# A change to a kernel

A Trainium2 kernel in Tile. Each change is traced through the code before it is run; then its result is given, and at the end why.

## The inputs

From the reference program:

~~~python
D_MODEL = 2048
BATCH = 1
SEQ = 128
DEPTH = 2
DEC_BATCH = 1
DEC_SEQ = 128
PAST_LEN = 128
GRID_W = 64
CHUNK = 128
QBLOCK = 128
A_WIDTH = 1024
A_GROUPS = 8
A_GDIM = A_WIDTH // A_GROUPS
NA_HEADS = 16
NA_HEAD_DIM = 64
NA_WIDTH = NA_HEADS * NA_HEAD_DIM
NA_KH_MAX = 8
NA_KW = 16
D_FF = 4 * D_MODEL
ROPE_THETA = 10000.0
EPS = 1e-6
N_MOD = 6
IN_COLS = 2 * A_WIDTH + 3 * NA_WIDTH + 2 * D_MODEL
SPLITS = [int(s) for s in np.cumsum([A_WIDTH, A_WIDTH, NA_WIDTH, NA_WIDTH, NA_WIDTH, D_MODEL])]
kernel_name = 'hybrid_gmlp_natten_prefix_diffusion_step'
_first_inputs = setup_inputs
_narrow_inputs = setup_inputs
~~~

The reference program's inputs, by name, type and shape:

~~~text
x_prompt: float32 [1, 128, 2048]
x_sample: float32 [1, 128, 2048]
cache_ctx_k: float32 [1, 2, 16, 128, 64]
cache_ctx_v: float32 [1, 2, 16, 128, 64]
c: float32 [1, 2048]
c_ctx: float32 [2048]
w_mod: float32 [2, 2048, 12288]
b_mod: float32 [2, 12288]
g_pre_mix: float32 [2, 2048]
g_post_mix: float32 [2, 2048]
g_pre_ffn: float32 [2, 2048]
g_post_ffn: float32 [2, 2048]
w_in: float32 [2, 2048, 9216]
sgu_ln_g: float32 [2, 1024]
sgu_ln_b: float32 [2, 1024]
sgu_w: float32 [2, 8, 128, 128]
sgu_b: float32 [2, 8, 128]
na_rpb: float32 [2, 16, 15, 31]
w_pa: float32 [2, 1024, 2048]
w_pb: float32 [2, 1024, 2048]
w_out: float32 [2, 2048, 2048]
w_ff1: float32 [2, 2048, 8192]
w_ff2: float32 [2, 8192, 2048]
~~~

## The kernel

This version passes the check below. Parts that the changes do not touch are left out, as marked.

~~~python
import numpy as np
import concourse.bass as bass
import concourse.tile as tile
from concourse import mybir
from concourse.masks import make_identity
F32 = mybir.dt.float32
BF16 = mybir.dt.bfloat16
F32R = mybir.dt.float32r
U8 = mybir.dt.uint8
AF = mybir.ActivationFunctionType
OP = mybir.AluOpType
AX = mybir.AxisListType
D = 2048
T = 256
DEPTH = 2
EPS = 1e-6
NEG = -3.0e38
# ... lines 18 to 25 stand in the diff
for _l in range(DEPTH):
    for _ms in ((1, 0), (2,), (4, 3), (5,)):
        MOD_QUADS += [(_l, _m, _q) for _q in range(4) for _m in _ms]
BG_LIMIT = 5.0
# ... lines 30 to 56 stand in the diff
        self.after = 0
class Group:
    __slots__ = ("n", "tok", "rhs", "post", "ps", "part", "acc")
    def __init__(self, n, rhs, post, tok=False):
        self.n, self.rhs, self.post, self.tok = n, rhs, post, tok
        self.ps = self.acc = None
        self.part = False
def _metered(load, key, fn, fixed, per_k):
    def call(out, *a, **k):
        n = 1
        for d in out.shape[1:]:
            n *= d
        load[key] += fixed + per_k * n / 1000.0
        return fn(out, *a, **k)
    return call
class _Meter:
    def __init__(self, load, eng):
        self.load, self.eng = load, eng
    def __getattr__(self, name):
        fast = name in ("tensor_scalar", "tensor_copy")
        return _metered(self.load, "dve", getattr(self.eng, name), 0.08, 0.55 if fast else 1.05)
def body(tc, io):
# ... lines 79 to 99 stand in the diff
        return tinyp.tile([128, 16], F32, tag="tiny", name="tiny")[:, :n]
    def aux():
        return psa.tile([128, 512], F32, tag="aux", name="aux")
    def v4(t, n=4):
        return t.rearrange("p (b t) -> p b t", b=n)
    def f(t):
        return t.bitcast(F32)
    load = dict(dve=0.0, act=0.0)
    act = _metered(load, "act", nc.scalar.activation, 0.2, 0.83)
    dve = _Meter(load, nc.vector)
    tt = dve.tensor_tensor
    X = {}
    def load_x(src):
        for c in range(4):
            X[c] = v4(u4())
            nc.sync.dma_start(X[c], src[:, 4 * c:4 * c + 4, :])
# ... lines 116 to 126 left out
    sbc = cst.tile([128, 2, D], F32, name="sbc")
    c2 = sbc[:, 0, :32]
    nc.sync.dma_start(c2, io["c2"].rearrange("g (p f) -> (g p) f", f=32))
    act(c2, c2, AF.Silu)
    ident = cst.tile([128, 128], F32, name="ident")
    make_identity(nc, ident)
    ones = cst.tile([128, 128], F32, name="ones")
    dve.memset(ones, 1.0)
    epsb = cst.tile([128, 1], F32, name="epsb")
    dve.memset(epsb, EPS)
    neg = cst.tile([128, 1], F32, name="neg")
    dve.memset(neg, NEG)
# ... lines 139 to 144 stand in the diff
        return mv[:, l, m, kt, g:g + 1]
    def derive(l, m, k0, nk):
        ready.update((l, m, k) for k in range(k0, k0 + nk))
        d = mv[:, l, m, k0:k0 + nk, :]
        if m in (1, 4):
            g = gv[:, l, 0 if m == 1 else 2, k0:k0 + nk]
            dve.scalar_tensor_tensor(d, d, 1.0, g[:, :, None].to_broadcast([128, nk, 2]), op0=OP.add, op1=OP.mult)
        elif m in (2, 5):
            g = gv[:, l, 1 if m == 2 else 3, k0:k0 + nk]
            tt(d, d, g[:, :, None].to_broadcast([128, nk, 2]), op=OP.mult)
    def mod_dot(job):
        l, m, q, k = job.mod
        if k == 0:
            modacc[l, m] = tiny(16).rearrange("p (k h g) -> p k h g", k=4, h=2)
        part = modacc[l, m]
        for g in range(2):
            dve.scalar_tensor_tensor(job.raw if g else junk, job.raw, 1.0,
                                     sbc[:, g, 1024 * (k % 2):1024 * (k % 2) + 1024], op0=OP.mult, op1=OP.mult,
                                     accum_out=part[:, k // 2, k % 2, g:g + 1])
# ... lines 164 to 169 left out
    bg, bgm = [], []
    def pump(queue):
        if queue:
            try:
                next(queue[0])
            except StopIteration:
                queue.pop(0)
    def drain(queue):
        while queue:
            pump(queue)
# ... lines 180 to 182 left out
        for _ in range(FIN_LAG):
# ... lines 184 to 192 left out
        tt(d, d, bm, op=OP.add)
        derive(l, m, k0, nb)
    def mod_mm(job):
# ... lines 196 to 200 left out
        r = v4(job.raw, nk)
# ... lines 202 to 204 left out
                             start=kt < 4, stop=kt > 11, skip_group_check=True, tile_position=(0, 32 * c))
        if k0 + nk == 16:
            bgm.append(mod_fin(l, m, 4 * q + (2 * (k // 4) if job.fine else 0), nb, p))
    def mod_jobs(n):
        l, m, q = MOD_QUADS[n]
        return [Job(io["wm"][8 * n + k], mod=(l, m, q, k), fine=n < 2) for k in range(8)]
    def pair():
        return u4(F32R).rearrange("p (k h t) -> p k h t", k=2, h=2)
# ... lines 213 to 224 stand in the diff
    def spread(r):
        o = aux()
# ... lines 227 to 238 stand in the diff
        if first:
            tt(acc, s[:, 0, :], s[:, 1, :], op=OP.add)
        else:
            tt(s[:, 0, :], s[:, 0, :], s[:, 1, :], op=OP.add)
            tt(acc, acc, s[:, 0, :], op=OP.add)
    def h_part(todo, tiles, r2, l, ma, mb, c, steps, flush):
        def finish():
            t, hl, s, u = todo.pop(0)
            tt(hl[:, u, 1, :], t[:, s, :], f(hl[:, u, 0, :]), op=OP.subtract)
        t, hls = tiles
        for b0, n in steps:
            s = slice(b0, b0 + n)
            if r2 is not None:
                tt(t[:, s, :], X[c][:, s, :], r2[:, None, :T].to_broadcast([128, n, T]), op=OP.mult)
            for b in range(b0, b0 + n):
                for g in range(2):
                    w = t[:, b, 128 * g:128 * g + 128]
                    sc, sh = mat(l, ma, 4 * c + b, g), mat(l, mb, 4 * c + b, g)
                    if g == 0 or n == 1:
                        dve.tensor_scalar(w, w, sc, sh, op0=OP.mult, op1=OP.add)
                    else:
                        act(w, w, AF.Identity, scale=sc, bias=sh)
            hl, u = hls[b0 // 2], slice(b0 % 2, b0 % 2 + n)
            act(hl[:, u, 0, :], t[:, s, :], AF.Copy)
            todo.append((t, hl, s, u))
            if len(todo) > 1:
# ... lines 265 to 286 stand in the diff
        wh, wl = job.parts
        n = (2 if job.kh < 2 else 4) if G.part else 2 * G.n
        for j in range(2):
            kt = 2 * job.kh + j
# ... lines 291 to 297 stand in the diff
                    nc.tensor.matmul(o, hh, wl[:, j, :], start=False, stop=False)
                    nc.tensor.matmul(o, lo, wh[:, j, :], start=False, stop=last)
            else:
                hh, lo = hl[:, 0, :], hl[:, 1, :]
                for b in range(4):
                    o = G.ps[:, T * b:T * b + T]
                    s = slice(128 * b, 128 * b + 128)
                    kw = dict(skip_group_check=True)
                    nc.tensor.matmul(o, wh[:, j, s], hh, start=first and b % 2 == 0, stop=False, **kw)
                    nc.tensor.matmul(o, wh[:, j, s], lo, start=False, stop=False, **kw)
                    nc.tensor.matmul(o, wl[:, j, s], hh, start=False, stop=last, **kw)
    def gtiles(src, G):
        return [Job(src[k], G, k) for k in range(G.n)]
    def mixing(l, hs):
        S = {}
        st = S.setdefault
        pre, seq = [], []
        def open_layer():
            S["wsT"] = u4()
            nc.sync.dma_start(S["wsT"], io["wsT"][l])
            for n in ("lng", "lnb", "bs"):
                t = u4()
# ... lines 320 to 329 stand in the diff
            def post(ps):
                t = u4()
                act(t, ps, AF.Gelu_apprx_tanh)
                st("u", []).append(t)
                if a == 0:
                    open_layer()
                else:
                    bg.append(sgu())
            return post
# ... lines 339 to 385 left out
        def rope(ap):
            sh = v4(s2())
# ... lines 388 to 392 left out
        def post_q(a):
            def post(ps):
                t = u4()
                act(t, ps, AF.Copy, scale=0.125)
                st("q", []).append(v4(t))
                bg.append(rope(v4(t)[:, :, 128:]))
            return post
        def post_k(a):
            def post(ps):
                p = v4(ps)
                if a == 0:
                    S["kp"] = u4()
                t = v4(u4())
                nc.sync.dma_start(t[:, :, 128:], io["ckT"][l][:, 4 * a:4 * a + 4, :])
                act(t[:, :, :128], p[:, :, 128:], AF.Copy)
                act(v4(S["kp"], 8)[:, 4 * a:4 * a + 4, :], p[:, :, :128], AF.Copy)
                st("kx", []).append(t)
                bg.append(rope(t[:, :, :128]))
                if a == 1:
# ... lines 412 to 418 stand in the diff
                    S["cv"] = u4()
                    nc.sync.dma_start(S["cv"], io["cv"][l])
                for g in range(2):
                    act(S["v"][g][:, 512 * a:512 * a + 512], ps[:, 512 * g:512 * g + 512], AF.Copy)
                if a == 1:
                    nc.sync.dma_start(io["state_v"][l], S["v"][0])
                    bg.append(attention())
            return post
        def load_bias(t):
            b = s2()
            nc.sync.dma_start(b, io["bias"][l, t])
            S["bias", t] = b
        def attention():
            yb = [pair() for _ in range(4)]
            for t in range(4):
                a, b0 = t // 2, (2 * t) % 4
                sc = [aux(), aux()]
                q, kx = S["q"][a], S["kx"][a]
                for b in range(2):
                    for s in range(2):
                        rows = slice(64 * s, 64 * s + 64)
# ... lines 440 to 487 left out
            for t in range(2):
                sc = [aux(), aux()]
                kp = v4(S["kp"], 8)
                for b in range(4):
                    for s in range(2):
                        rows = slice(64 * s, 64 * s + 64)
# ... lines 494 to 502 left out
                for s in range(2):
                    for b in range(4):
                        i = 4 * s + b
                        act(p8[:, i, :], sc[s][:, 128 * b:128 * b + 128], AF.Exp, bias=mx[:, i:i + 1], scale=1.0,
                            accum_out=sm[:, i:i + 1])
# ... lines 508 to 528 left out
                for e in range(2):
                    act(yb[2 * t + e][:, :, 0, :128], v4(o)[:, 2 * e:2 * e + 2, :], AF.Copy)
                yield
                for e in range(2):
                    y = yb[2 * t + e]
                    tt(y[:, :, 1, :128], v4(o)[:, 2 * e:2 * e + 2, :], f(y[:, :, 0, :128]), op=OP.subtract)
            for n in ("q", "kx", "kp", "v", "cv"):
                del S[n]
            S["ybv"] += yb
        m, mg = {}, []
        def until(key):
            def go():
                while not S[key]:
# ... lines 542 to 560 stand in the diff
            return post
        def merge(t, ma):
            tt(t, t, ma, op=OP.add)
            yield
            yield
            for e in range(2):
                o = aux()
                for b in range(2):
                    for g in range(2):
                        c = 512 * g + 256 * e + 128 * b
                        nc.tensor.transpose(o[:, T * b + 128 * g:T * b + 128 * g + 128], t[:, c:c + 128], ident)
                hl = pair()
                act(hl[:, :, 0, :], v4(o, 2), AF.Copy, scale=0.5)
                yield
                yield
                dve.scalar_tensor_tensor(hl[:, :, 1, :], v4(o, 2), 0.5, f(hl[:, :, 0, :]), op0=OP.mult, op1=OP.subtract)
                mg.append(hl)
        def merged(n):
            def go():
# ... lines 580 to 591 stand in the diff
        fi = lambda n, post: gtiles(wi[l, n], Group(8, hs, post))
        for a in range(2):
            seq.append(gi(2 + a, post_av(a)))
        for a in range(2):
            seq.append(fi(a, post_au(a)))
        for a in range(2):
            seq.append(fi(4 + a, post_q(a)))
        for a in range(2):
            seq.append(fi(6 + a, post_k(a)))
        for a in range(2):
            seq.append(gi(8 + a, post_v(a)))
        for j in range(4):
            seq.append(gi(10 + j, post_gate("sg")))
            if j == 0:
                seq.append(until("yav"))
            seq.append(gtiles(io["pa"][l, j], Group(4, S["yav"], post_pa(j), True)))
        for j in range(4):
            seq.append(gi(14 + j, post_gate("sg")))
            if j == 0:
# ... lines 611 to 655 stand in the diff
                act(t, ps, AF.Relu)
                act(t, t, AF.Square)
                for h in range(2):
# ... lines 659 to 741 stand in the diff
        r = []
        for k in range(modi[0], modi[0] + n):
            r += [(j, MOD_ON_PE[k]) for j in mod_jobs(k)]
        modi[0] += n
        mods.extend(r)
        mloads.extend(j for j, _ in r)
        return r
    def lay(seq):
        for s in seq:
            if not isinstance(s, list):
# ... lines 752 to 759 stand in the diff
            pace(halves, k)
        return go
    def pace(halves, k):
        P["t0"], P["m0"] = P["t"], P["md"]
        P["ml"] = MOD_LIMIT[k]
        P["rate"] = (P["end"] - P["md"]) / (halves * PACE[k])
    def need(n):
        def go():
            while P["md"] < 8 * n:
                advance()
# ... lines 770 to 780 stand in the diff
        nc.sync.dma_start(ropec, io["rope"])
        start["m"] = u4()[:, :128]
        nc.sync.dma_start(start["m"], io["cmask"])
        nc.sync.dma_start(sd.rearrange("g (p f) -> (g p) f", f=32), c2)
    def start_mask():
        dve.tensor_copy(cmask, start["m"])
    start = {}
    def start_norm():
        acc = s2()[:, :T]
        for c in range(4):
            sq = u4()
# ... lines 792 to 802 left out
    def start_h(c, steps=((0, 1), (1, 1), (2, 2))):
        def go():
            drain(bgm)
            if steps[0][0] == 0:
                start["t"] = X[c], [pair(), pair()]
                hs[0].extend(start["t"][1])
            if P["cap"] == 0:
                P["cap"] = 1
                advance()
            h_part([], start["t"], None, 0, 1, 0, c, steps, True)
            P["cap"] = SPLIT_BUFS if c == 3 else START_SPLIT
# ... lines 814 to 817 left out
    def spread_s(force=False):
        while P["s"] and (force or P["t"] >= P["s0"]):
            g, k = P["s"].pop(0)
            nc.sync.dma_start(sbc[:, g, k], sd[g:g + 1, k].to_broadcast([128, 1024]))
            P["s0"] += S_STEP
    seqs = [mixing(0, hs[0]), ffn(0, hs[1]), mixing(1, hs[2]), ffn(1, hs[3])]
    lead = seqs[0][0][:LEAD]
    for gt in lead:
        gt[0].group.part = True
    def more(i, n, nxt):
        items.append(n)
        mloads.extend(j for j, _ in nxt[:n])
# ... lines 830 to 836 stand in the diff
    mloads[:] = [j for j, _ in nxt[:8]]
    nxt = nxt[8:]
    load_x(io["xT"])
    items += [4, start_norm, lambda: drain(bgm), 4, start_h(0, ((0, 1), (1, 1))), lambda: scale_x(1, 2, 3)]
    for i, gt in enumerate(lead):
        if i == LEAD - 1:
            items.append(start_h(0, ((2, 2),)))
        lead_job(gt[0])
        more(i, FINE_MODS[i], nxt)
    for q in range(4):
        for i, gt in enumerate(lead):
            if i == LEAD - 1 and q < 3:
                items.append(start_h(q + 1))
            for j in gt[2 * q:2 * q + 2] if q else gt[1:2]:
                lead_job(j)
            if i == 4 and q < 2:
                items.append(start_mask if q else start_rest)
            if q < 3:
                if i == 0:
                    nxt = take_quads(2)
# ... lines 857 to 917 stand in the diff
            if P["ns"] < P["nl"] and P["sp"] < P["cap"]:
                split(loads[P["ns"]])
                P["ns"] += 1
                P["sp"] += 1
                P["live"] -= 1
                moved = True
            if not moved:
                return
    def one_mod():
        j, on_pe = mods[P["md"]]
        if not on_pe:
# ... lines 929 to 955 stand in the diff
                    if load["dve"] < P["ml"]:
                        one_mod()
# ... lines 958 to 978 stand in the diff
def _tiles(w):
    n, g = w.shape[-2] // 256, w.shape[-1] // 512
    w = w.reshape(w.shape[:-2] + (n, 2, 128, g, 512))
    w = np.moveaxis(w, -2, -5)
    w = np.swapaxes(w, -3, -2)
    return np.ascontiguousarray(w).reshape(w.shape[:-2] + (1024,))
def _layout(I):
    f32 = np.float32
# ... lines 987 to 992 stand in the diff
    A["bmod"] = I["b_mod"].reshape(L, 6, 16, 128).transpose(3, 0, 1, 2)
    A["gv"] = np.stack([I["g_pre_mix"], I["g_post_mix"], I["g_pre_ffn"], I["g_post_ffn"]], axis=1).reshape(
        L, 4, 16, 128).transpose(3, 0, 1, 2)
    A["wi"] = _tiles(I["w_in"])
    A["pa"] = _tiles(I["w_pa"])
    A["pb"] = _tiles(I["w_pb"])
    A["wo"] = _tiles(I["w_out"])
    A["f1"] = _tiles(I["w_ff1"])
    A["f2"] = _tiles(I["w_ff2"])
    pe = _tiles(I["w_mod"]).reshape(L, 6, 4, 8, 128, 1024)
    fine = I["w_mod"][0][:, :2 * D].reshape(4, 4, 128, 2, 8, 256)[:, :, :, :, :2]
    fine = fine.transpose(3, 4, 0, 2, 1, 5).reshape(2, 8, 128, 1024)
# ... lines 1005 to 1017 left out
    cols = np.arange(64)
    cidx = np.clip(cols[None, :] - cols[:, None] + 15, 0, 30)
    rows = np.arange(2)
    ridx = rows[None, :] - rows[:, None] + 7
    bias = I["na_rpb"][:, :, ridx[:, None, :, None], cidx[None, :, None, :]]
    bias = bias.reshape(L, 4, 2, 2, 128, 128).transpose(0, 1, 4, 3, 2, 5)
# ... lines 1024 to 1026 left out
    A["cmask"] = np.tile(~ok, (2, 2)).astype(f32)
# ... lines 1028 to 1036 left out
        rope[p, 1] = np.sin(ang.astype(np.float64)) * (-1.0 if d % 32 < 16 else 1.0)
    A["rope"] = rope
    return {k: np.ascontiguousarray(v) for k, v in A.items()}
def kernel(**inputs):
    import concourse.bacc as bacc
    from concourse.bass_utils import run_bass_kernel_spmd
    arrays = _layout({k: np.asarray(v) for k, v in inputs.items()})
    nc = bacc.Bacc("TRN2", target_bir_lowering=False, num_devices=1)
# ... lines 1045 to 1056 stand in the diff
            np.ascontiguousarray(sk), np.ascontiguousarray(sv))
~~~

## The check

Each version is built for the chip and then run in the instruction-level simulator with its race detector on. The run must end, and the outputs must be finite and agree with the reference within bounds. A version can fail by a data race, a semaphore race, a deadlock, NaN or inf, wrong values, a read of memory that it has not written, or a refusal by the build. The simulator fills memory that was never written with NaN and refuses most reads of bytes that still belong to an earlier tile. Tile gives a tile its slot at its first write; tiles of one tag take their slots in the order in which the code first writes them, while other ready work may be reordered; a deadlock over slots is found when the kernel is built. The race detector takes semaphore waits and drains, with what follows from them, as order. Queue order serves between TensorE's matmuls and transposes, except in the row-tile case below; on another engine it does not order a compute instruction's write after an earlier compute instruction's read, whatever the distance. It also counts as data races, when nothing orders them, two engines on one PSUM bank and 32-partition quadrant, reads included; two matmuls from different row tiles of one tiling mode into one bank and quadrant; and two Pool instructions in which different Q7 cores both read or both write the same 16 partitions, the cores being counted from each operand's start partition. A wait on an engine's compute instruction covers its earlier compute instructions. Most reads of SBUF or PSUM bytes last written under another tensor's name are refused, padding included.

## Change 1, to the kernel above

~~~diff
--- before.py
+++ after.py
@@ -18,8 +18,9 @@
 RAW_BUFS = 6
 MOD_BUFS = 4
 SPLIT_BUFS = 4
-U4_BUFS = 25
-S2_BUFS = 5
+HELD = 8
+BUFS = 42
+S2_BUFS = 6
 LEAD = 7
 START_MODS = [2, 2, 2, 2, 4, 4, 0]
 MOD_QUADS = []
@@ -30,27 +31,20 @@
 MOD_LIMIT = [2.0, 2.0, 2.0, 2.0]
 START_SPLIT = 3
 FINE_MODS = [0, 4, 4, 0, 0, 0, 0]
-ENDS = [18, 30, 42, 48]
-PE_QUADS = set(range(11)) | {18, 19, 30, 31, 42, 43}
+ENDS = [20, 34, 44, 48]
+PE_QUADS = set(range(11)) | {18, 19}
 FIN_LAG = 4
 MOD_AGE = 4
 START_BUFS = 6
 PACE = [0.6, 0.92, 0.92, 0.92]
 S_START = 60
 S_STEP = 4
-X_STEPS = [[(0, 4)], [(0, 4)], [(0, 4)], [(0, 2), (2, 4)]]
-HOLD = 1
-H_STEPS = [3, 0, 0, 1]
-H_FLUSH = (2, 3)
-H_DRAIN = (2, 3)
-X_BUFS = 6
-X_LEAD = 16
-FILLS = [2, 2, 4, 2, 0, 0, 2, 2, 2]
 MOD_ON_PE = [n in PE_QUADS for n in range(48)]
 LAST = [11, 4, 11, 4]
+CHAIN_AT = (0, 1, 3, 4, 5, 6, 7, 8, 9, 10, 11, 12)
 SWAP16 = [i ^ 16 for i in range(32)]
 class Job:
-    __slots__ = ("src", "raw", "group", "kh", "parts", "mod", "fine", "after", "extra")
+    __slots__ = ("src", "raw", "group", "kh", "parts", "mod", "fine", "after")
     def __init__(self, src, group=None, kh=0, mod=None, fine=False):
         self.src, self.group, self.kh, self.mod, self.fine = src, group, kh, mod, fine
         self.raw = self.parts = None
@@ -79,21 +73,18 @@
     nc = tc.nc
     pools = [
         tc.tile_pool(name="const", bufs=1),
-        tc.tile_pool(name="raw", bufs=RAW_BUFS),
-        tc.tile_pool(name="mraw", bufs=MOD_BUFS),
-        tc.tile_pool(name="spl", bufs=SPLIT_BUFS),
-        tc.tile_pool(name="u4", bufs=U4_BUFS),
+        tc.tile_pool(name="u4", bufs=BUFS),
         tc.tile_pool(name="s2", bufs=S2_BUFS),
-        tc.tile_pool(name="tiny", bufs=12),
+        tc.tile_pool(name="tiny", bufs=16),
         tc.tile_pool(name="psm", bufs=2, space=bass.MemoryType.PSUM),
         tc.tile_pool(name="psa", bufs=4, space=bass.MemoryType.PSUM),
         tc.tile_pool(name="psd", bufs=1, space=bass.MemoryType.DRAM),
     ]
-    cst, rawp, mrawp, splp, u4p, s2p, tinyp, psm, psa, psd = [p.__enter__() for p in pools]
+    cst, u4p, s2p, tinyp, psm, psa, psd = [p.__enter__() for p in pools]
     ms = tc.manual_schedule()
     ms.__enter__()
-    def u4(dt=F32):
-        return u4p.tile([128, 1024], dt, tag="u4", name="u4")
+    def u4(dt=F32, name="u4"):
+        return u4p.tile([128, 1024], dt, tag="u4", name=name)
     def s2(dt=F32):
         return s2p.tile([128, 512], dt, tag="s2", name="s2")
     def tiny(n):
@@ -139,6 +130,8 @@
     sd = psd.tile([2, D], F32, name="sd")
     mv = cst.tile([128, DEPTH, 6, 16, 2], F32, name="mv")
     junk = cst.tile([128, 1024], BF16, name="junk")
+    dump = cst.tile([128, 512], BF16, name="dump")
+    gd = psd.tile([DEPTH, 2, 2, D], F32, name="gd")
     ready = set()
     def mat(l, m, kt, g):
         assert (l, m, kt) in ready
@@ -213,12 +206,8 @@
     def hi_lo(t, hl):
         act(hl[:, :, 0, :], t, AF.Copy)
         tt(hl[:, :, 1, :], t, f(hl[:, :, 0, :]), op=OP.subtract)
-    def ones_sum(o, t, first, last):
-        n = t.shape[1]
-        for b in range(n):
-            nc.tensor.matmul(o[:, :T], ones, t[:, b, :], start=first and b == 0, stop=last and b == n - 1)
     def rms_cols(src):
-        r = tiny(2)
+        r = tiny(src.shape[1])
         act(r, src, AF.Sqrt, bias=epsb, scale=1.0 / D)
         dve.reciprocal(r, r)
         return r
@@ -227,12 +216,6 @@
         for g in range(2):
             nc.tensor.transpose(o[:, 128 * g:128 * g + 128], r[:, g:g + 1].to_broadcast([128, 128]), ident)
         return o
-    def rms_diag(o):
-        d = tiny(2)
-        for g in range(2):
-            dve.scalar_tensor_tensor(junk[:, :128], o[:, 128 * g:128 * g + 128], 1.0, ident, op0=OP.mult, op1=OP.mult,
-                                     accum_out=d[:, g:g + 1])
-        return rms_cols(d)
     def fold(acc, sq, first):
         s = v4(sq)
         tt(s[:, 0:2, :], s[:, 0:2, :], s[:, 2:4, :], op=OP.add)
@@ -265,22 +248,13 @@
                 finish()
         while flush and todo:
             finish()
-    def h_steps(hs, r2, l, ma, mb):
-        todo = []
-        for c in range(4):
-            t, hls = v4(u4()), [pair(), pair()]
-            hs.extend(hls)
-            h_part(todo, (t, hls), r2, l, ma, mb, c, ((0, 1), (1, 1), (2, 2)) if c == 0 else ((0, 2), (2, 2)),
-                   c in H_FLUSH)
-            yield
     def split(job):
-        wh = splp.tile([128, 2, 512], F32R, tag="wh", name="wh")
-        wl = splp.tile([128, 2, 512], F32R, tag="wl", name="wl")
+        wh, wl = v4(u4(F32R, "wh"), 2), v4(u4(F32R, "wl"), 2)
         r = v4(job.raw, 2)
         act(wh, r, AF.Copy)
         tt(wl, r, f(wh), op=OP.subtract)
         job.parts = (wh, wl)
-    def mm_half(job):
+    def mm_half(job, gs=(0, 1)):
         G = job.group
         if G.ps is None:
             G.ps = psm.tile([128, 1024], F32, tag="mm", name="mm")
@@ -291,7 +265,7 @@
             hl = G.rhs[kt // 2][:, kt % 2]
             first, last = kt % n == 0, kt % n == n - 1
             if G.tok:
-                for g in range(2):
+                for g in gs:
                     o = G.ps[:, 512 * g:512 * g + 512]
                     hh, lo = (hl[:, h, 128 * g:128 * g + 128] for h in range(2))
                     nc.tensor.matmul(o, hh, wh[:, j, :], start=first, stop=False)
@@ -320,10 +294,10 @@
                 nc.sync.dma_start(t, io[n][l:l + 1, :].to_broadcast([128, 1024]))
                 S[n] = t
         def post_av(a):
-            def post(ps):
-                if a == 0:
+            def post(ps, gs):
+                if a == 0 and gs[0] == 0:
                     S["av"] = [u4(), u4()]
-                for g in range(2):
+                for g in gs:
                     act(S["av"][g][:, 512 * a:512 * a + 512], ps[:, 512 * g:512 * g + 512], AF.Gelu_apprx_tanh)
             return post
         def post_au(a):
@@ -412,7 +386,7 @@
                     nc.sync.dma_start(io["state_k"][l], S["kp"])
             return post
         def post_v(a):
-            def post(ps):
+            def post(ps, gs):
                 if a == 0:
                     S["v"] = [u4(), u4()]
                     load_bias(0)
@@ -542,19 +516,19 @@
                     pump(bg)
             return go
         def post_gate(key):
-            def post(ps):
+            def post(ps, gs):
                 t = u4()
                 act(t, ps, AF.Tanh, scale=0.5)
                 S[key] = t
             return post
         def post_pa(j):
-            def post(ps):
+            def post(ps, gs):
                 t = S.pop("sg")
                 dve.scalar_tensor_tensor(t, t, 1.0, ps, op0=OP.add, op1=OP.mult)
                 m[j] = t
             return post
         def post_pb(j):
-            def post(ps):
+            def post(ps, gs):
                 t = S.pop("sg")
                 dve.scalar_tensor_tensor(t, t, 1.0, ps, op0=OP.add, op1=OP.mult)
                 bg.append(merge(t, m.pop(j)))
@@ -580,12 +554,13 @@
                 while len(mg) < n:
                     pump(bg)
             return go
-        Y = {"y": [], "acc": None}
+        Y = new_out(l, 2)
         def post_out(o):
-            def post(ps):
+            def post(ps, gs):
                 if o == 0:
-                    load_x(io["xT"] if l == 0 else xd)
-                out_stats(Y, ps, o, l, 2)
+                    load_rows(io["x"] if l == 0 else xd)
+                for g in gs:
+                    out_stats(Y, ps[:, 512 * g:512 * g + 512], o, g)
             return post
         wi = io["wi"]
         gi = lambda n, post: gtiles(wi[l, n], Group(8, hs, post, True))
@@ -611,45 +586,43 @@
                 seq.append(until("ybv"))
             seq.append(gtiles(io["pb"][l, j], Group(4, S["ybv"], post_pb(j), True)))
         for o in range(4):
-            jobs = gtiles(io["wo"][l, o], Group(8, mg, post_out(o)))
+            jobs = gtiles(io["wo"][l, o], Group(8, mg, post_out(o), True))
             if o == 0:
                 for k in range(4):
                     seq += [merged(2 * k + 2), jobs[2 * k:2 * k + 2]]
             else:
                 seq.append(jobs)
         return seq, Y
-    def out_stats(Y, src, o, l, m, plus=None):
-        if o == 0:
-            Y["acc"] = s2()[:, :T]
-            act(tiny(1), epsb, AF.Sqrt)
-        sq = u4()
-        if o < 3:
-            if plus is not None:
-                tt(src, src, plus, op=OP.add)
-            act(sq, src, AF.Square)
-            fold(Y["acc"], sq, o == 0)
-        else:
-            ends = [slice(0, 512), slice(512, 1024)]
-            if plus is not None:
-                for e in ends:
-                    tt(src[:, e], src[:, e], plus[:, e], op=OP.add)
-            for e in ends:
-                act(sq[:, e], src[:, e], AF.Square)
-            for e in range(2):
-                s = v4(sq)[:, 2 * e:2 * e + 2, :]
-                tt(s[:, 0, :], s[:, 0, :], s[:, 1, :], op=OP.add)
-                tt(Y["acc"], Y["acc"], s[:, 0, :], op=OP.add)
-        if len(Y["y"]) <= o:
-            Y["y"].append(u4())
-        y = v4(Y["y"][o])
-        s = v4(src)
-        for b in range(4):
-            for g in range(2):
-                w = slice(128 * g, 128 * g + 128)
-                act(y[:, b, w], s[:, b, w], AF.Copy, scale=mat(l, m, 4 * o + b, g))
+    def new_out(l, m):
+        return {"l": l, "m": m, "st": [tiny(4) for _ in range(2)]}
+    def load_rows(src):
+        for o in range(4):
+            X[o] = v4(u4(), 2)
+            nc.sync.dma_start(X[o], src[:, o])
+    def load_gate(Y):
+        def go():
+            l, m = Y["l"], Y["m"]
+            o = aux()
+            nc.tensor.transpose(o[:32, :128], mv[:, l, m].rearrange("p k g -> p (k g)"), ident)
+            t = s2()[:32, :128]
+            act(t, o[:32, :128], AF.Copy)
+            d = gd[l, m // 3]
+            nc.sync.dma_start(d.rearrange("g (k p) -> k g p", p=128), t)
+            Y["y"] = []
+            for k in range(4):
+                y = v4(u4(), 2)
+                Y["y"].append(y)
+                for g in range(2):
+                    nc.sync.dma_start(y[:, g, :], d[g:g + 1, 512 * k:512 * k + 512].to_broadcast([128, 512]))
+        return go
+    def out_stats(Y, src, o, g):
+        act(dump, src, AF.Square, accum_out=Y["st"][g][:, o:o + 1])
+        y = Y["y"][o][:, g, :]
+        tt(y, src, y, op=OP.mult)
     def ffn(l, hs):
         seq = []
-        Y = {"y": [], "acc": None}
+        Y = new_out(l, 5)
+        acc = []
         def post_ff1(hid):
             def post(ps):
                 t = u4()
@@ -659,83 +632,101 @@
                     hid.append(pair())
                     hi_lo(v4(t)[:, 2 * h:2 * h + 2, :], hid[-1])
             return post
+        def post_ff1_rows(hid):
+            def turn(t, g):
+                yield
+                o = aux()
+                for b in range(4):
+                    nc.tensor.transpose(o[:, 128 * b:128 * b + 128], t[:, 128 * b:128 * b + 128], ident)
+                w = slice(128 * g, 128 * g + 128)
+                for e in range(2):
+                    act(hid[e][:, :, 0, w], v4(o)[:, 2 * e:2 * e + 2, :], AF.Copy)
+                yield
+                for e in range(2):
+                    tt(hid[e][:, :, 1, w], v4(o)[:, 2 * e:2 * e + 2, :], f(hid[e][:, :, 0, w]), op=OP.subtract)
+            def post(ps, gs):
+                for g in gs:
+                    if g == 0:
+                        hid.extend([pair(), pair()])
+                    t = s2()
+                    act(t, ps[:, 512 * g:512 * g + 512], AF.Relu)
+                    act(t, t, AF.Square)
+                    bg.append(turn(t, g))
+            return post
         def post_ff2(c, o):
-            def post(ps):
+            def post(ps, gs):
                 if c == 0:
-                    t = u4()
-                    act(t, ps, AF.Copy)
-                    Y["y"].append(t)
+                    acc.append(u4())
+                    act(acc[o], ps, AF.Copy)
                 elif c < 3:
-                    t = Y["y"][o]
-                    tt(t, t, ps, op=OP.add)
+                    tt(acc[o], acc[o], ps, op=OP.add)
                 else:
-                    out_stats(Y, Y["y"][o], o, l, 5, ps)
+                    for g in gs:
+                        w = slice(512 * g, 512 * g + 512)
+                        tt(acc[o][:, w], acc[o][:, w], ps[:, w], op=OP.add)
+                        out_stats(Y, acc[o][:, w], o, g)
             return post
         for c in range(4):
             hid = []
             for o in range(4):
-                seq.append(gtiles(io["f1"][l, 4 * c + o], Group(8, hs, post_ff1(hid))))
+                rows = c == o == 0
+                seq.append(gtiles(io["f1"][l, 4 * c + o],
+                                  Group(8, hs, (post_ff1_rows if rows else post_ff1)(hid), rows)))
             for o in range(4):
-                seq.append(gtiles(io["f2"][l, o, 8 * c:8 * c + 8], Group(8, hid, post_ff2(c, o))))
+                seq.append(gtiles(io["f2"][l, o, 8 * c:8 * c + 8], Group(8, hid, post_ff2(c, o), True)))
         return seq, Y
-    def boundary(Y, hs, nxt, spill=None):
-        B = {}
-        def fill(k):
-            for _ in range(FILLS[k] if nxt and k < len(FILLS) else 0):
-                advance()
-                one_mod()
-                if P["md"] % 8 == 0:
-                    next(bgm[-1], None)
-        def s1():
-            fill(0)
-            o = aux()
-            for g in range(2):
-                nc.tensor.matmul(o[:, 2 * g:2 * g + 2], Y["acc"][:, 128 * g:128 * g + 128], ones[:, 0:2],
-                                 start=True, stop=True)
-            fill(1)
-            B["r"] = spread(rms_cols(o[:, 0:4:2]))
-            fill(2)
-        def s2_():
-            o = B["r"]
-            for c in range(4):
-                y = v4(Y["y"][c])
-                xc = X[c]
-                sq = v4(u4()) if nxt else None
-                for b0, b1 in X_STEPS[c]:
-                    b = slice(b0, b1)
-                    tt(y[:, b, :], y[:, b, :], o[:, None, :T].to_broadcast([128, b1 - b0, T]), op=OP.mult)
-                    tt(xc[:, b, :], xc[:, b, :], y[:, b, :], op=OP.add)
-                    if nxt is None:
-                        nc.sync.dma_start(io["yT"][:, 4 * c + b0:4 * c + b1, :], xc[:, b, :])
-                        continue
-                    act(sq[:, b, :], xc[:, b, :], AF.Square)
-                    if c == b0 == 0:
-                        B["o"] = aux()
-                    ones_sum(B["o"], sq[:, b, :], c == b0 == 0, c == 3 and b1 == 4)
-                if spill is not None:
-                    nc.sync.dma_start(spill[:, 4 * c:4 * c + 4, :], xc)
-                if nxt is not None:
-                    fill(3 + c)
-        def s3():
-            cols = rms_diag(B["o"])
-            fill(7)
-            r2 = spread(cols)
-            fill(8)
-            B["h"] = h_steps(hs, r2, *nxt)
-            steps(H_STEPS[0])()
-            P["hold"] = False
-        def steps(n):
-            def go():
-                for _ in range(n):
-                    if B.setdefault("n", 0) in H_DRAIN:
-                        drain(bgm)
-                    B["n"] += 1
-                    next(B["h"])
-                fill(8 + B["n"])
-            return go
+    def chain(Y, hs, nxt, spill, g):
+        def rms(st):
+            s = tiny(1)
+            dve.tensor_reduce(s, st, axis=AX.X, op=OP.add)
+            return rms_cols(s)
+        r = rms(Y["st"][g])
+        yield
+        st = tiny(4)
+        for o in range(4):
+            x = X[o][:, g, :]
+            dve.scalar_tensor_tensor(x, Y["y"][o][:, g, :], r, x, op0=OP.mult, op1=OP.add)
+            if nxt is None:
+                nc.sync.dma_start(io["y"][:, o, g], x)
+                continue
+            act(dump, x, AF.Square, accum_out=st[:, o:o + 1])
+            if spill is not None:
+                nc.sync.dma_start(spill[:, o, g], x)
         if nxt is None:
-            return [s1, s2_]
-        return [s1, s2_, s3], steps
+            return
+        yield
+        r2 = rms(st)
+        yield
+        ln, ma, mb = nxt
+        w = slice(128 * g, 128 * g + 128)
+        def low(o, t):
+            for e in range(2):
+                hl = hs[2 * o + e]
+                tt(hl[:, :, 1, w], t[:, 2 * e:2 * e + 2, :], f(hl[:, :, 0, w]), op=OP.subtract)
+        t = None
+        for o in range(4):
+            xr = s2()
+            dve.tensor_scalar(xr, X[o][:, g, :], r2, None, op0=OP.mult)
+            if t is not None:
+                low(o - 1, t)
+            yield
+            if g == 0:
+                hs.extend([pair(), pair()])
+            ps = aux()
+            for b in range(4):
+                nc.tensor.transpose(ps[:, 128 * b:128 * b + 128], xr[:, 128 * b:128 * b + 128], ident)
+            t = v4(s2())
+            for b in range(4):
+                sc, sh = mat(ln, ma, 4 * o + b, g), mat(ln, mb, 4 * o + b, g)
+                src = v4(ps)[:, b, :]
+                if b % 2 == 0:
+                    dve.tensor_scalar(t[:, b, :], src, sc, sh, op0=OP.mult, op1=OP.add)
+                else:
+                    act(t[:, b, :], src, AF.Identity, scale=sc, bias=sh)
+            for e in range(2):
+                act(hs[2 * o + e][:, :, 0, w], t[:, 2 * e:2 * e + 2, :], AF.Copy)
+            yield
+        low(3, t)
     modi = [0]
     items, loads, mloads, mods = [], [], [], []
     def take_quads(n):
@@ -752,8 +743,15 @@
                 items.append(s)
                 continue
             for j in s:
-                items.append(j)
+                items.append((j, (0, 1), True))
                 loads.append(j)
+    def lay_halves(jobs, nows=None):
+        for g in range(2):
+            for k, j in enumerate(jobs):
+                if nows is not None:
+                    items.append(nows(8 * g + k))
+                items.append((j, (g,), g == 1))
+        loads.extend(jobs)
     def to_end(n, halves, k):
         def go():
             P["end"] = 8 * n
@@ -770,11 +768,17 @@
                 one_mod()
             drain(bgm)
         return go
-    def hold():
-        P["hold"] = True
-    def extra(n):
+    def cap(n):
         def go():
-            P["xb"] = n
+            P["cap"] = n
+        return go
+    chains = [[], []]
+    def step(g, n, *args):
+        def go():
+            if n == 0:
+                chains[g].append(chain(*args, g))
+            if n in CHAIN_AT and chains[g]:
+                pump(chains[g])
         return go
     hs = [[] for _ in range(2 * DEPTH)]
     def start_rest():
@@ -830,7 +834,7 @@
         del nxt[:n]
     def lead_job(j):
         j.after = len(mloads)
-        items.append(j)
+        items.append((j, (0, 1), True))
         loads.append(j)
     first = take_quads(2)
     mods[:] = nxt = [first[8 * m + 4 * c + k] for c in range(2) for m in range(2) for k in range(4)]
@@ -857,61 +861,47 @@
                     del mloads[-16:]
                 more(i, START_MODS[i], nxt)
     items.append(load_s)
-    xd = psd.tile([128, 16, T], F32, name="xd")
+    xd = psd.tile([128, 4, 2, 512], F32, name="xd")
     take_quads(len(MOD_QUADS) - 8)
     lay(seqs[0][0][LEAD:-LAST[0]])
-    items.append(need(12))
-    lay(seqs[0][0][-LAST[0]:])
-    items.insert(len(items) - HOLD, hold)
-    items.insert(len(items) - X_LEAD, extra(X_BUFS))
     for i in range(1, 5):
-        Y = seqs[i - 1][1]
+        seq, Y = seqs[i - 1]
+        items += [need((12, 24, 36, 48)[i - 1]), load_gate(Y)]
+        lay(seq[-LAST[i - 1]:-1])
+        items.insert(len(items) - 8, cap(HELD))
+        items.append(need(ENDS[i - 1]))
+        args = (Y, hs[i], (i // 2, 1, 0) if i % 2 == 0 else (i // 2, 4, 3), xd if i == 2 else None) if i < 4 else (
+            Y, None, None, None)
+        first = (lambda a: lambda p: (lambda: step(0, p - 8, *a)()))(args)
+        lay_halves(seq[-1], first)
         if i == 4:
-            items += boundary(Y, None, None)
+            items += [step(1, p, *args) for p in range(2)]
             break
-        nxt = (i // 2, 1, 0) if i % 2 == 0 else (i // 2, 4, 3)
-        items.append(need(ENDS[i - 1]))
-        chain, steps = boundary(Y, hs[i], nxt, xd if i == 2 else None)
-        items += chain
-        items.append(extra(0))
-        items.append(to_end(ENDS[i], 8 * (26 if i == 2 else 32), i))
-        first = seqs[i][0][0]
-        for j, n in zip(first, H_STEPS[1:]):
-            lay([[j]])
-            items.append(steps(n))
-        lay([first[len(H_STEPS) - 1:]])
+        def second(p, a=args):
+            def go():
+                step(0, p + 8, *a)()
+                step(1, p, *a)()
+            return go
+        lay_halves(seqs[i][0][0], second)
+        items.append(cap(SPLIT_BUFS))
+        items.append(to_end(ENDS[i], 8 * (24 if i == 2 else 30), i))
         lay(seqs[i][0][1:-LAST[i]])
-        items.append(need((0, 24, 36, 48)[i]))
-        lay(seqs[i][0][-LAST[i]:])
-        if i < 3:
-            items.insert(len(items) - HOLD, hold)
-            items.insert(len(items) - X_LEAD, extra(X_BUFS))
-    P = dict(nl=0, nm=0, ns=0, live=0, mlive=0, xlive=0, sp=0, cap=0, md=0, t=0, free=False, hold=False, xb=0, ml=0.0, t0=0, m0=0, rate=0.0, s0=S_START,
+    P = dict(nl=0, nm=0, ns=0, live=0, mlive=0, sp=0, cap=0, md=0, t=0, free=False, ml=0.0, t0=0, m0=0, rate=0.0, s0=S_START,
              s=[(g, slice(k, k + 1024)) for g in range(2) for k in (0, 1024)], end=8 * ENDS[0])
-    def fetch(j, pool, tag):
-        j.raw = pool.tile([128, 1024], F32, tag=tag, name=tag)
+    def fetch(j, name):
+        j.raw = u4(name=name)
         j.after = P["t"]
         nc.sync.dma_start(j.raw, j.src)
     def advance():
         while True:
             moved = False
-            if P["nm"] < len(mloads) and (P["mlive"] < MOD_BUFS or P["xlive"] < (START_BUFS if P["nm"] < 64 else P["xb"])):
-                j = mloads[P["nm"]]
-                j.extra = P["mlive"] >= MOD_BUFS
-                if j.extra:
-                    fetch(j, u4p, "u4")
-                    P["xlive"] += 1
-                else:
-                    fetch(j, mrawp, "mraw")
-                    P["mlive"] += 1
+            if P["nm"] < len(mloads) and P["mlive"] < MOD_BUFS + (START_BUFS if P["nm"] < 64 else 0):
+                fetch(mloads[P["nm"]], "mraw")
+                P["mlive"] += 1
                 P["nm"] += 1
                 moved = True
-            if P["hold"]:
-                if moved:
-                    continue
-                return
-            if P["nl"] < len(loads) and P["live"] < RAW_BUFS and loads[P["nl"]].after <= P["nm"]:
-                fetch(loads[P["nl"]], rawp, "raw")
+            if P["nl"] < len(loads) and P["live"] < RAW_BUFS - (P["cap"] == HELD) * 2 and loads[P["nl"]].after <= P["nm"]:
+                fetch(loads[P["nl"]], "raw")
                 P["nl"] += 1
                 P["live"] += 1
                 moved = True
@@ -929,27 +919,30 @@
             spread_s(True)
         (mod_mm if on_pe else mod_dot)(j)
         P["md"] += 1
-        P["xlive" if j.extra else "mlive"] -= 1
+        P["mlive"] -= 1
     def quota():
         return P["m0"] + P["rate"] * (P["t"] - P["t0"])
-    def ease():
+    def ease(n):
         for k in load:
-            load[k] = max(0.0, load[k] - 2.62)
+            load[k] = max(0.0, load[k] - 2.62 * n)
     for it in items:
-        advance()
         if callable(it):
+            if not P["free"]:
+                advance()
             it()
         elif isinstance(it, int):
             for _ in range(it):
                 advance()
                 one_mod()
         else:
+            advance()
+            job, gs, last = it
             pump(bgm)
             if max(load.values()) < BG_LIMIT:
                 pump(bg)
-            mm_half(it)
-            P["sp"] -= 1
-            P["t"] += 1
+            mm_half(job, gs)
+            P["sp"] -= last
+            P["t"] += len(gs) / 2 if job.group.tok else 1
             spread_s()
             if P["free"] and P["md"] < min(P["nm"], P["end"], quota()) and P["t"] - mods[P["md"]][0].after >= MOD_AGE:
                 if not mods[P["md"]][1]:
@@ -958,21 +951,22 @@
                 elif P["md"] + 1 < P["nm"] and P["t"] - mods[P["md"] + 1][0].after >= MOD_AGE:
                     one_mod()
                     one_mod()
-            ease()
-            G = it.group
-            if G.part and it.kh in (0, 1, 3, 5, 7):
-                if it.kh == 0:
+            ease(len(gs) / 2)
+            G = job.group
+            if G.part and job.kh in (0, 1, 3, 5, 7):
+                if job.kh == 0:
                     G.acc = u4()
                     act(G.acc, G.ps, AF.Copy)
                 else:
                     tt(G.acc, G.acc, G.ps, op=OP.add)
                 G.ps = None
-                if it.kh == 7:
-                    G.post(G.acc)
+                if job.kh == 7:
+                    G.post(*((G.acc, gs) if G.tok else (G.acc,)))
                     G.acc = None
-            elif it.kh == G.n - 1:
-                G.post(G.ps)
-                G.ps = None
+            elif job.kh == G.n - 1:
+                G.post(*((G.ps, gs) if G.tok else (G.ps,)))
+                if last:
+                    G.ps = None
     ms.__exit__(None, None, None)
     for p in reversed(pools):
         p.__exit__(None, None, None)
@@ -987,6 +981,7 @@
     L = DEPTH
     A = {}
     xx = np.concatenate([I["x_prompt"][0], I["x_sample"][0]], axis=0)
+    A["x"] = xx.reshape(2, 128, 4, 512).transpose(1, 2, 0, 3)
     A["xT"] = xx.T.reshape(16, 128, T).transpose(1, 0, 2)
     cc = np.stack([I["c_ctx"], I["c"][0]], axis=-1)
     A["cT"] = cc.reshape(16, 128, 2).transpose(1, 0, 2)
@@ -1045,12 +1040,12 @@
     io = {}
     for n, a in arrays.items():
         io[n] = nc.dram_tensor(n, a.shape, mybir.dt.from_np(a.dtype), kind="ExternalInput").ap()
-    for n, s in (("yT", (128, 16, T)), ("state_k", (DEPTH, 128, 1024)), ("state_v", (DEPTH, 128, 1024))):
+    for n, s in (("y", (128, 4, 2, 512)), ("state_k", (DEPTH, 128, 1024)), ("state_v", (DEPTH, 128, 1024))):
         io[n] = nc.dram_tensor(n, s, F32, kind="ExternalOutput").ap()
     with tile.TileContext(nc) as tc:
         body(tc, io)
     r = run_bass_kernel_spmd(nc, [arrays], core_ids=[0]).results[0]
-    y = r["yT"].transpose(2, 1, 0).reshape(T, D)
+    y = r["y"].transpose(2, 0, 1, 3).reshape(T, D)
     sk = r["state_k"].reshape(DEPTH, 2, 64, 8, 128).transpose(0, 3, 1, 4, 2).reshape(1, DEPTH, 16, 128, 64)
     sv = r["state_v"].reshape(DEPTH, 128, 16, 64).transpose(0, 2, 1, 3).reshape(1, DEPTH, 16, 128, 64)
     return (np.ascontiguousarray(y[None, :128]), np.ascontiguousarray(y[None, 128:]),
~~~

### Trace

1. Hunks in order.
 - Constants: `BUFS = 42` replaces the raw, mraw, spl and u4 pools. `HELD = 8`, `S2_BUFS = 6`, and new `ENDS`, `PE_QUADS` and `CHAIN_AT`.
 - Pools: one u4 tag holds raw, mraw, wh and wl; tiny goes to 16; `dump` (SBUF) and `gd` (DRAM) are new.
 - `ones_sum`, `rms_diag`, `h_steps` and `boundary` go. `mm_half` takes `gs`, and token-major posts take `gs`.
 - `load_rows`, `load_gate`, `post_ff1_rows` and `chain` are new, and `out_stats` is rewritten. `wo` and `f2` become token-major.
 - Layout: `lay_halves`, `cap` and `step`; `xd` becomes [128,4,2,512].
 - Main loop: items are triples, and a callable skips `advance()` when free. Host: input `x`, output `y`.

2. SBUF space. Before, 24 + 16 + 32 + 100 = 172 KiB for the four pools. Now 42 × 4 = 168 KiB. s2 adds 2 KiB, dump 1 KiB and tiny a fraction. The sum shrinks.

3. Are the gate rows ready at `load_gate`? `MOD_QUADS` per layer is 8 quads for (1,0), 4 for m=2, 8 for (4,3) and 4 for m=5. So m=2 of layer 0 is complete at 12, m=5 at 24, and layer 1's at 36 and 48. `need((12, 24, 36, 48)[i - 1])` matches, and it ends in `drain(bgm)`, so `derive` has been issued. `mat` in `chain` asserts (4,3) at 20, (1,0) of layer 1 at 32 and (4,3) at 44. `ENDS` 20, 34, 44 cover these.

4. `load_gate` itself. `mv[:, l, m]` is [128,16,2], viewed as [128,32]. The transpose gives [32,128] with row 2k+g, copied by ACT to s2. The DMA goes to `d.rearrange("g (k p) -> k g p", p=128)`, which is [16,2,128], from a [32,128] source. Element order agrees: k, then g, then p. Is the rank mismatch refused? The destination cannot merge k and g (steps 128 and 2048). The Trainium skill warns against SBUF patterns whose later dim steps partitions; here the SBUF source as written keeps all 32 partitions in dim 0, and only the DRAM side is 3-D. No printed line shows a shape-equality test or its absence, so this stays a residual risk for H. The readback `d[g:g+1, ...].to_broadcast([128, 512])` touches only written columns of a Tile-tracked DRAM tile.

5. Numerics of the new epilogue. `y` is the gate on features, multiplied in place by the output: `tt(y, src, y)`, with one PSUM input at most. The square sum goes to `st[g][:, o]`, then tensor_reduce, then Sqrt with 1/D, then reciprocal. `x = y*r + x` follows. `A["x"]` is [128,4,2,512], index (token, o, g, feature), matching `X[o][:, g, :]`. The output transpose (2,0,1,3) gives g, token, o, feature, which is right. `dump` is bf16 but its `accum_out` is F32.

6. Chain stepping. Yields are 3 + 8 = 11, so 12 pumps end it; `CHAIN_AT` has 12 entries.
 - Chain 0 starts at p=8 of the last group, after g=0's job 7 called `post` with (0,), so all four `st[0]` columns exist.
 - In the next group, p=0 gives n=8, whose pump issues `low(1)`; hs[0..3] are then complete for g=0.
 - p=2 issues `low(2)` (hs 4 and 5), and p=4 gives n=12, `low(3)`. Job 4 needs hs[4] and job 6 needs hs[6]; both are written.
 - For g=1, p=8 gives n=8 and `low(1)`; p=12 gives `low(3)` before job kh=4. Closed.
 - For i=4, pumps at n=0 and 1 store and return; later calls see an empty list.

7. PSUM in halves. `G.ps` is two banks; g=0 uses the first and g=1 the second. `post` for g=0 reads bank 0 while TensorE writes bank 1. ACT Square and DVE multiply share a bank, as do the `chain` reads alternating engines by b; Tile serialises two engines within one tensor's bank. `if last: G.ps = None` keeps the tile for g=1.

8. Split holding. In the g=0 pass no split is released (`P["sp"] -= last`), so 8 are needed, and `cap(HELD)` is set 8 items earlier. In the g=1 pass each release lets one split of the next group in. The load order follows the item order: `seq[-LAST:-1]`, `seq[-1]`, then the next first group.

9. Do u4 slots exceed 42? Splits cost 2 each.
 - FFN steady, f2 with c=1 or 2: X 4, hs 8, hid 8, acc 4, raw 6, splits 8, mods 4 = 42. The split transient: 6 raws + 6 + 2 = 14, the same sum.
 - The last f1 post of such a c: hid 8, `t` 1, splits 6: 41; `t` ends in `hi_lo` there.
 - f2 at c=3: hs gone, y 4 added: 38.
 - Under HELD, group o=2: X 4, y 4, acc 2, hid 8, mods 4, raw 4, splits 16 = 42. `RAW_BUFS - 2` is what holds it.
 - Last group, g=0: acc 1, 41. At p=13: hid 3, hs 2, 38. Next group with hs 8 and y: 40, and y ends at p=1.
 - After `cap(SPLIT_BUFS)`: raw 6, splits 14, X 4, hs 8, hid 2, mods 4 = 38.
 - Mixing tail: mg 8, X 4, y 4, mods 4, raw 4, splits 16 = 40.
 The sums land on the limit, never above it.

10. Start phase: hs 6, two X, 7 accs, 10 mods, 6 raws, 3 splits: 37. After quad 8 the mod limit is 4, so the last pass has hs 8, about 11 others, raw 6, splits 8, mods 4: 37.

11. Attention: hs 8, q, kx, kp, v and cv 8, yav 4 with m up to 3, then m 4, sg 1, yb up to 4, plus probability tiles in left-out lines. With raw, splits and mods at 18, 24 remain where 25 stood before. At `until`, `if not P["free"]: advance()` leaves one split consumed, so 26 remain there. The deciding temporaries are left out, so a slot deadlock is possible but not shown.

12. s2 and aux. A chain holds at most two s2 tiles; chain 1 reaches n=4 as chain 0 finishes at n=12; a turn adds one or two. Six suffice on the printed lines. `chain` consumes each aux within one pump.

13. `post_ff1_rows`: `turn` needs four pumps per g, and hid[0..1] is first read 24 jobs later, after three f1 groups. `pump(bg)` runs on any job with load below 5, and `ease` removes 2.62 per job, so it finishes. Posts called with `gs` are exactly the token groups: gi, pa, pb, wo, f2 and the rows group.

14. X lifetime: loaded at wo o=0, kept through the FFN, spilled at i=2 to `xd[:, o, g]`, and reloaded as `src[:, o]` whole, with both g halves written. Tile orders these DRAM accesses.

15. Weighing. No certain fault appears. The riskiest new access is u4 allocation under HELD, closed at 42 by `RAW_BUFS - (P["cap"] == HELD) * 2`. Next come the unseen attention temporaries (D) and the mismatched DMA ranks (H). The forecast is a pass.

Verdict before the run: it passes the check (chance of passing: 69 in 100).

### Result

The version passed the check. It also gave the right result on a Trainium2 chip.

## Why change 1 passed

A near version deadlocked:

~~~text
DeadlockException: Deadlock detected!
Tile wl_12955 (needed by I-12957, InstTensorTensor from kernel.py::64) is waiting for a slot of tag 'u4' of pool 'u4' (bufs=42); all of that tag's slots are held by mraw_12611, mraw_12670, mraw_12710, mraw_12753, raw_12844, raw_12862, raw_12880, raw_12898, raw_12916, raw_12934, u4_11616, u4_11619, u4_11885, u4_11888, u4_12151, u4_12154, u4_12421, u4_12424, u4_12432, u4_12435, u4_12438, u4_12441, u4_5507, u4_5509, u4_5511, u4_5513, u4_7901, wh_12822, wh_12840, wh_12858, wh_12876, wh_12894, wh_12912, wh_12930, wh_12954, wl_12823, wl_12841, wl_12859, wl_12877, wl_12895, wl_12913, wl_12931.
[cut]
~~~

From that version to this one:

~~~diff
--- before.py
+++ after.py
@@ -21,5 +21,5 @@
 HELD = 8
 BUFS = 42
-S2_BUFS = 5
+S2_BUFS = 6
 LEAD = 7
 START_MODS = [2, 2, 2, 2, 4, 4, 0]
@@ -901,5 +901,5 @@
                 P["nm"] += 1
                 moved = True
-            if P["nl"] < len(loads) and P["live"] < RAW_BUFS and loads[P["nl"]].after <= P["nm"]:
+            if P["nl"] < len(loads) and P["live"] < RAW_BUFS - (P["cap"] == HELD) * 2 and loads[P["nl"]].after <= P["nm"]:
                 fetch(loads[P["nl"]], "raw")
                 P["nl"] += 1
~~~

The deciding place is the last FFN output group, laid by `lay_halves`. Its g=0 pass frees no split, because the g=1 pass reads the same `wh`/`wl` pairs again (`P["sp"] -= last` subtracts zero there), so eight pairs must coexist before g=1 frees the first.

At g=0 the `u4` tag carries X 4, `y` 4, one `acc`, `hid` 8, mods 4 and splits 16, which is 37. With `RAW_BUFS - (P["cap"] == HELD) * 2` the raws are 4, giving 41 of 42.

The near version kept `P["live"] < RAW_BUFS`, so 6 raws and 43 tiles. Its message shows this: 4 mraw, 6 raw, 17 `u4` (8 + 4 + 4 + 1), 8 `wh` and 7 `wl` fill 42, and `wl_12955`, the eighth low half, is refused. The six raws precede it in code order: the oldest, `raw_12844`, is the one this split reads, and the other five belong to the next group and are split only later. The g=0 pass needs the eighth split, and g=1, which would free slots, comes after it. Reading the 17 as `hid`, `y`, X and `acc` is likely, from id order.

The deciding rule comes from the code and the message: slots go in code order, and a tile needed before any holder can be released deadlocks.

The trace in hindsight. The forecast was right. Step 9 decided it, with step 8 naming the held splits: "Last group, g=0: acc 1, 41" recounts correctly and becomes the message's 43 with two more raws. One claim there is false: for group o=2, "`RAW_BUFS - 2` is what holds it". Six raws make 44 there, yet the near run went past it to one remaining `acc`; each o=2 job frees its own split, so the excess only waits. Step 15 repeats it with "closed at 42"; the deciding sum is 41. Step 13 miscounts too: `turn` has two yields, so three pumps end it, not four, which only adds room.

Step 4's DMA ranks and step 11's attention tiles were open, the latter resting on left-out lines. The build settles both for this version.

To carry over. When separate pools are merged into one tag and a loop holds several tiles until a second pass, add up every holder, prefetches included, at the point where the last held tile is first written. Separate an excess that earlier work will free from one that only later work can free.
